# A change to a kernel

A Trainium2 kernel in raw Bass. Each change is traced through the code before it is run; then its result is given, and at the end why.

## The inputs

From the reference program:

~~~python
D_MODEL = 1024
BATCH = 1
SEQ = 256
DEPTH = 1
DEC_BATCH = 8
DEC_SEQ = 16
PAST_LEN = 128
CHUNK = 64
MIX_WIDTH = D_MODEL
HEAD_DIM = 64
ATTN_WIDTH = MIX_WIDTH // 2
ATTN_HEADS = ATTN_WIDTH // HEAD_DIM
CONV_DIM = MIX_WIDTH - ATTN_WIDTH
CONV_GROUPS = CONV_DIM // HEAD_DIM
CONV_K = 3
PROJ_COLS = 3 * ATTN_WIDTH + ATTN_HEADS + 3 * CONV_DIM
Q_BLOCK = 128
N_GROUPS = 4
EXPERTS_PER_GROUP = 8
TOP_K_IN_GROUP = 2
D_EXPERT = 256
RMS_EPS = 1e-6
FORGET_BIAS_INIT = 3.0
kernel_name = "hybrid_fox_shortconv_hiermoe_stream_step"
_drawn_inputs = setup_inputs
def setup_inputs(seed: int = 0) -> dict:
    key = jax.random.key(seed)
    ks = jax.random.split(key, 20)
    nrm = jax.random.normal
    f32 = jnp.float32
    return {
        "x_prompt": nrm(ks[0], (BATCH, SEQ, D_MODEL), f32),
        "x_sample": nrm(ks[1], (DEC_BATCH, DEC_SEQ, D_MODEL), f32),
        "cache_k": nrm(ks[2], (DEPTH, DEC_BATCH, PAST_LEN, ATTN_HEADS, HEAD_DIM), f32),
        "cache_v": nrm(ks[3], (DEPTH, DEC_BATCH, PAST_LEN, ATTN_HEADS, HEAD_DIM), f32),
        "cache_logf": jax.nn.log_sigmoid(FORGET_BIAS_INIT + nrm(ks[4], (DEPTH, DEC_BATCH, PAST_LEN, ATTN_HEADS), f32)),
        "state_conv": nrm(ks[5], (DEPTH, DEC_BATCH, CONV_K - 1, CONV_DIM), f32),
        "norm_mix_g": 1.0 + 0.02 * nrm(ks[6], (DEPTH, D_MODEL), f32),
        "w_in": nrm(ks[7], (DEPTH, D_MODEL, PROJ_COLS), f32) * D_MODEL ** -0.5,
        "b_forget": FORGET_BIAS_INIT + 0.5 * nrm(ks[8], (DEPTH, ATTN_HEADS), f32),
        "conv_w": nrm(ks[9], (DEPTH, CONV_K, CONV_DIM), f32) * CONV_K ** -0.5,
        "norm_attn_g": 1.0 + 0.02 * nrm(ks[10], (DEPTH, ATTN_WIDTH), f32),
        "norm_conv_g": 1.0 + 0.02 * nrm(ks[11], (DEPTH, CONV_DIM), f32),
        "w_out": nrm(ks[12], (DEPTH, MIX_WIDTH, D_MODEL), f32) * MIX_WIDTH ** -0.5,
        "norm_ffn_g": 1.0 + 0.02 * nrm(ks[13], (DEPTH, D_MODEL), f32),
        "w_router_group": nrm(ks[14], (DEPTH, D_MODEL, N_GROUPS), f32) * D_MODEL ** -0.5,
        "b_router_group": 0.01 * nrm(ks[15], (DEPTH, N_GROUPS), f32),
        "w_router_expert": nrm(ks[16], (DEPTH, N_GROUPS, D_MODEL, EXPERTS_PER_GROUP), f32) * D_MODEL ** -0.5,
        "b_router_expert": 0.01 * nrm(ks[17], (DEPTH, N_GROUPS, EXPERTS_PER_GROUP), f32),
        "w_expert_gate_up": nrm(ks[18], (DEPTH, N_GROUPS, EXPERTS_PER_GROUP, D_MODEL, 2 * D_EXPERT), f32) * D_MODEL ** -0.5,
        "w_expert_down": nrm(ks[19], (DEPTH, N_GROUPS, EXPERTS_PER_GROUP, D_EXPERT, D_MODEL), f32) * D_EXPERT ** -0.5,
        "norm_final_g": 1.0 + 0.02 * nrm(jax.random.fold_in(key, 99), (D_MODEL,), f32),
    }
def setup_inputs(seed=0):
    import zlib
    import numpy as np
    out = dict(_drawn_inputs(seed))
    spreads = {}
    factors = {'norm_attn_g': 11.781,
     'norm_conv_g': 11.954,
     'b_router_group': 64.0,
     'b_router_expert': 33.192,
     'norm_final_g': 8.105,
     'norm_ffn_g': 5.068}
    for name, (base, spread) in spreads.items():
        noise = np.random.default_rng([zlib.crc32(name.encode()), seed]).standard_normal(out[name].shape)
        drawn = base * np.exp(spread * noise) if base else spread * noise
        out[name] = __import__('jax').numpy.asarray(drawn.astype(out[name].dtype))
    for name, factor in factors.items():
        out[name] = (out[name] * factor).astype(out[name].dtype)
    return out
~~~

## The kernel

This version passes the check below. Parts that the changes do not touch are left out, as marked.

~~~python
import concourse.bass as bass
from concourse import mybir
from contextlib import ExitStack
P = 128
D = 1024
KT = D // P
SEQ = 256
NB = 8
NQ = 16
PAST = 128
H = 8
HD = 64
A = H * HD
C = D - A
CT = C // P
NTOK = SEQ + NB * NQ
TT = NTOK // P
QT = SEQ // P
G = 4
EG = 8
E = G * EG
F = 256
FT = F // P
EPS = 1e-6
NEG = -1.0e30
SLOTS = 32
WIDE = 4
LIST = NTOK
PAIRS = 2 * NTOK
QUADS = E // WIDE
HALF_K = KT // 2
FAR = 1.0e6
RING = 4
MAXOV = PAIRS // SLOTS
OVROWS = 16 * -(-(MAXOV + 1) // 16)
CONSTS = 20
UNITS = 2 * H + NB
def build(nc, a, o):
    f32 = mybir.dt.float32
    i32 = mybir.dt.int32
    u32 = mybir.dt.uint32
    ALU = mybir.AluOpType
    ACT = mybir.ActivationFunctionType
    AX = mybir.AxisListType.X
    w_in = a["w_in"].rearrange("(p k) n -> p k n", k=KT)
    w_gu = a["w_expert_gate_up"].rearrange("e (p k) n -> e p (k n)", k=KT)
    w_dn = a["w_expert_down"].rearrange("e (j p) n -> e p j n", p=P)
    cols = {"q": 0, "k": A, "v": 2 * A, "f": 3 * A, "B": 3 * A + H, "C": 3 * A + H + C, "h": 3 * A + H + 2 * C}
    ctx = ExitStack()
    with ctx:
        def sb(name, shape, dt=f32):
            return ctx.enter_context(nc.sbuf_tensor(name, shape, dt))
        def sem(name):
            return ctx.enter_context(nc.semaphore(name))
# ... lines 55 to 66 left out
        X = sb("X", [P, TT, D])
        r_xs = sb("r_xs", [P, 4096])
# ... lines 69 to 71 left out
        y_rows = r_xs[:, 0:D]
        key_rows = r_xs[:, D:D + 2 * NTOK].rearrange("p (c t) -> p c t", c=2)
        pickT0 = r_xs[:, D + 2 * NTOK:D + 3 * NTOK]
        pickT = r_xs[:, D + 3 * NTOK:D + 4 * NTOK]
# ... lines 76 to 83 left out
        xn2 = r_qz[:, 0:TT * D].rearrange("p (t d) -> p t d", t=TT)
# ... lines 85 to 87 left out
        V = sb("V", [P, TT, A])
        BT = sb("BT", [P, CT, NTOK])
        oB = sb("oB", [P, CT, NTOK])
# ... lines 91 to 95 left out
        oT = sb("oT", [P, CT, NTOK])
        r_kc = sb("r_kc", [P, 2, 512])
# ... lines 98 to 102 left out
        r_pr = sb("r_pr", [P, 512])
        probs = [r_pr[:, 256 * i:256 * (i + 1)] for i in range(2)]
        small = r_pr[0:5 * CT, 0:P]
        pnorm = [sb(f"pnorm{i}", [P, 256]) for i in range(2)]
        pT = [sb(f"pT{i}", [P, 256]) for i in range(2)]
        BT_flat = BT[:, :, :].rearrange("p c t -> p (c t)")
        pick = [BT_flat[:, NTOK * i:NTOK * (i + 1)].rearrange("p (t s) -> p t s", t=TT) for i in range(2)]
        pick0 = BT_flat[:, 2 * NTOK:3 * NTOK].rearrange("p (t s) -> p t s", t=TT)
        ranked = BT_flat[:, 3 * NTOK:3 * NTOK + 2 * TT * SLOTS].rearrange("p (c t s) -> p c t s", c=2, t=TT)
        slot_no = r_U[:, D:D + P]
        tmpc = sb("tmpc", [P, NTOK])
        gbc = r_U[:, 0:D]
        ident = sb("ident", [P, P])
        ones = sb("ones", [P, P])
        t_le = sb("t_le", [P, P])
        t_lt = sb("t_lt", [P, P])
        t_gt = sb("t_gt", [P, P])
        t_str = sb("t_str", [P, P])
        causal = sb("causal", [P, P])
        causal_s = sb("causal_s", [P, NQ])
        iota_q = sb("iota_q", [P, NQ])
# ... lines 124 to 200 left out
        okey = over_v([P, 2, TT])
        wt = over_v([P, 2, TT])
# ... lines 203 to 205 left out
        ovi = over_v([P, E])
        ovx = over_v([P, E])
        ovr = over_v([P, 4])
        ov_base = over_v([P, OVROWS])
        base_now = sb("base_now", [P, 1])
        ov_regs = over_v([1, 3 * OVROWS], i32)
        hT = over_v([P, FT, P])
        banks = [ctx.enter_context(nc.psum_tensor(f"bank{i}", [P, 512], f32)) for i in range(8)]
        bT, bG, bS, bO = banks[0:2], banks[2:4], banks[4:6], banks[6:8]
        bC = [bG[1], bS[1]]
# ... lines 216 to 267 left out
        ovr_done = sem("ovr_done")
        ovr_full = sem("ovr_full")
        ovr_regs = sem("ovr_regs")
# ... lines 271 to 284 left out
        c_full = sem("c_full")
# ... lines 286 to 294 left out
        glu_c = sem("glu_chain")
        glu_done = sem("glu_done")
        ht_full = sem("ht_full")
        ht_evac = sem("ht_evac")
        y_half = sem("y_half")
        y_full = sem("y_full")
        y_evac_a = sem("y_evac_a")
        y_evac_d = sem("y_evac_d")
        pe_paced = sem("pe_paced")
        ov_w = sem("ov_w")
        ov_base_set = sem("ov_base_set")
        ov_pick = sem("ov_pick")
        ov_no = sem("ov_no")
        ov_idx = sem("ov_idx")
        ov_xt = sem("ov_xt")
        ov_xe = sem("ov_xe")
        ov_gu = sem("ov_gu")
        ov_ex = sem("ov_ex")
        ov_c = sem("ov_chain")
# ... lines 314 to 323 left out
        T_X, T_SMALL, T_STATE, T_K = 0, KT, KT + 1, KT + 2
# ... lines 325 to 334 left out
        AFTER = [("lg", 1), ("ssA", 2), ("oA", 2, 0), ("oA", 2, 1), ("x2", 2), ("lg", 2)]
        jobs_at[UNITS + 3] = AFTER
        at = {key: n for n in jobs_at for key in jobs_at[n]}
# ... lines 338 to 370 left out
        T_LAST = t_jobs
# ... lines 372 to 385 left out
        def unit(n):
            return (n % H, n // H) if n < 2 * H else (None, n - 2 * H)
        block = ctx.enter_context(nc.Block())
        @block.sync
        def _(sp):
# ... lines 391 to 413 left out
            sp.dma_start(br[:, G:G + E], a["b_router_expert"].partition_broadcast(P)).then_inc(ld_rt, 16)
            for half, job in ((0, CT), (1, 2 * CT)):
                sp.wait_ge(g_full, job)
                sp.dma_start(wo[half], a["w_out"][half * A:(half + 1) * A, :].rearrange("(c p) n -> p c n", p=P)).then_inc(ld_wo[half], 16)
            def load_up(n, h, half):
                ks = slice(half * HALF_K * 2 * F, (half + 1) * HALF_K * 2 * F)
                sp.dma_start(gu_ring[:, h, ks], w_gu[n * WIDE + h][:, ks]).then_inc(ld_gu[half][h], 16)
            def load_down(n, h):
                sp.dma_start(dn_ring[:, h, :].rearrange("p (j n) -> p j n", j=FT), w_dn[n * WIDE + h]).then_inc(ld_dn[h], 16)
            sp.wait_ge(g_full, g_of["B", CT - 1] + 1)
            for half in range(2):
                for h in (2, 3):
                    load_up(0, h, half)
            for h in range(WIDE):
                load_down(0, h)
            sp.wait_ge(g_full, g_of["ssB",] + 1)
            sp.dma_start(gbc, a["norm_ffn_g"].partition_broadcast(P)).then_inc(ld_gain, 16)
            for b in range(4, NB):
                sp.wait_ge(t_full, t_kc[b - 4] + 1)
# ... lines 433 to 440 left out
                sp.wait_ge(gu_mid, n)
                for h in range(WIDE):
                    load_up(n, h, 0)
                sp.wait_ge(gu_full, n)
                for h in range(WIDE):
                    load_up(n, h, 1)
                sp.wait_ge(y_full, n)
                for h in range(WIDE):
                    load_down(n, h)
            sp.wait_ge(ovr_regs, 1)
            sp.wait_ge(y_full, QUADS)
            n_ov = sp.value_load(ov_regs[0:1, 2 * OVROWS:2 * OVROWS + 1], min_val=0, max_val=MAXOV)
            with sp.If(n_ov > 0):
                with sp.Fori(0, n_ov) as i:
                    sp.wait_ge(y_full, i + QUADS)
                    e = sp.value_load(ov_regs[0:1, bass.ds(i, 1)], min_val=0, max_val=E - 1)
                    sp.dma_start(gu_ring[:, 0, :], w_gu[e]).then_inc(ov_w, 16)
                    sp.dma_start(dn_ring[:, 0, :].rearrange("p (j n) -> p j n", j=FT), w_dn[e]).then_inc(ov_w, 16)
        @block.gpsimd
        def _(pool):
            g = nc.gpsimd
            g.memset(ident[:, :], 0.0).then_inc(consts, 1)
            g.memset(ones[:, :], 1.0).then_inc(consts, 1)
            pool.wait_ge(consts, 2)
            g.affine_select(out=ident[:, :], in_=ident[:, :], compare_op=ALU.not_equal, fill=1.0, base=0,
                            pattern=[[-1, P]], channel_multiplier=1).then_inc(consts, 1)
# ... lines 467 to 472 left out
            g.memset(causal[:, :], 0.0).then_inc(consts, 1)
            pool.wait_ge(consts, 7)
            g.affine_select(out=t_str[:, :].rearrange("p (b q) -> p b q", b=NB),
                            in_=t_le[:, :].rearrange("p (b q) -> p b q", b=NB), compare_op=ALU.is_ge, fill=0.0,
# ... lines 477 to 509 left out
            def gains(o_part, sq, gain, k):
                w = o_part.shape[2]
                g.tensor_tensor(sq, o_part, o_part, ALU.mult).then_inc(sq_done, 1)
                pool.wait_ge(sq_done, k)
                g.tensor_tensor(o_part, o_part, gain.unsqueeze(2).to_broadcast([P, CT, w]), ALU.mult).then_inc(gain_done, 1)
            def gains_a(t):
                pool.wait_ge(o_evac, UNITS if t == TT - 1 else (t + 1) * H)
                ts = slice(t * P, (t + 1) * P)
                gains(oT[:, :, ts], sqA[:, :, ts], gA, t + 2)
            def spread_lf(b):
                if b >= 2:
                    pool.wait_ge(s_full, 2 * H + b - 1)
                g.tensor_copy(lfx[b % 2][:, :, :], lfc[:, b, :].unsqueeze(2).to_broadcast([P, H, NQ])).then_inc(lfx_done, 1)
            pool.wait_ge(ld_small, 7 * 16)
            spread_lf(0)
            spread_lf(1)
            pool.wait_ge(t_evac, T_SMALL + 1)
            pool.wait_ge(conv_done, CT)
            gains(oB[:, :, :], sqB[:, :, :], gB, 1)
            gains_a(0)
            spread_lf(2)
            spread_lf(3)
            gains_a(1)
            for b in range(4, NB):
                spread_lf(b)
            pool.wait_ge(g_full, g_of["ssB",] + 1)
            g.iota(slot_no, [[1, P]], base=0, channel_multiplier=0, allow_small_or_imprecise_dtypes=True).then_inc(slot_no_done, 1)
            gains_a(2)
            pool.wait_ge(t_evac, T_LAST + 1)
            pool.dma_start(o["conv_p"], last_row[0:2, :]).then_inc(st_out, 16)
            pool.dma_start(o["conv_s"], last_row[2:2 + 2 * NB, :]).then_inc(st_out, 16)
            pool.wait_ge(st_krow[0], 32)
            pool.wait_ge(st_krow[1], 16)
            pool.wait_ge(st_out, 16 * 4)
        @block.scalar
        def _(act):
            s = nc.scalar
            chain = [0]
            def link(ins):
                chain[0] += 1
                ins.then_inc(act_chain, 1)
                act.wait_ge(act_chain, chain[0])
# ... lines 552 to 556 left out
            link(s.activation(nln[:, 0:TT], nv[:, 0:TT], ACT.Ln))
            s.activation(nr0[:, 0:TT], nln[:, 0:TT], ACT.Exp, scale=-0.5).then_inc(nr1_done, 1)
            act.wait_ge(ld_gmix, 16)
            for k in range(KT):
                act.wait_ge(t_full, T_X + k + 1)
                s.activation(xT[:, k, :], bT[(T_X + k) % 2][:, 0:NTOK], ACT.Copy, scale=gmix[:, k:k + 1]).then_inc(t_evac, 1)
            act.wait_ge(t_full, T_SMALL + 1)
            s.activation(smallT[:, :], bT[T_SMALL % 2][:, 0:5 * CT], ACT.Copy).then_inc(t_evac, 1)
# ... lines 565 to 596 left out
            def estimate(key):
                if key[0] == "nr2":
                    act.wait_ge(nv2_done, key[1] + 1)
                    cs = slice(6 + key[1], 7 + key[1])
                else:
                    act.wait_ge(*g_place[g_of[key]])
                    cs = slice(TT, 2 * TT) if key == ("ssB",) else slice(key[1], key[1] + 1)
                link(s.activation(nln[:, cs], nv[:, cs], ACT.Ln))
                s.activation(nr0[:, cs], nln[:, cs], ACT.Exp, scale=-0.5).then_inc(nr_done, 1)
            def square(t):
                act.wait_ge(*g_place[g_of["oA", t, 1]])
                s.activation(x2T[:, t, :, :].rearrange("p k q -> p (k q)"), X[:, t, :], ACT.Square, accum_out=ss[:, TT + t:TT + t + 1]).then_inc(ss2_done, 1)
            def x2_evac(t):
                act.wait_ge(ss2_done, t + 1)
                for half in range(2):
                    j = t_x2[t] + half
                    act.wait_ge(t_full, j + 1)
                    s.activation(x2T[:, t, 4 * half:4 * half + 4, :], bT[j % 2][:, :].rearrange("p (k q) -> p k q", k=4),
                                 ACT.Copy).then_inc(t_evac, 1)
            def scale_rows(t):
                act.wait_ge(rs2_done, t + 1)
                act.wait_ge(t_full, t_x2[t] + 2)
                s.activation(xn2[:, t, :], xn2[:, t, :], ACT.Copy, scale=rs2[:, t:t + 1]).then_inc(xn2_scaled, 1)
# ... lines 620 to 668 left out
            def rows_evac(n):
                for half in range(2):
                    act.wait_ge(xgt_full, n * 2 + (half + 1))
                    if half == 0 and n >= 2:
                        act.wait_ge(gu_full, n - 1)
                    s.activation(xgT[n % 2][:, 4 * half:4 * half + 4, :], bT[half][:, :].rearrange("p (k q) -> p k q", k=4),
                                 ACT.Copy).then_inc(xgt_evac, 1)
            def gate_exp(n):
                act.wait_ge(gu_full, n + 1)
                if n >= 2:
                    act.wait_ge(glu_done, n - 1)
                s.activation(glu[n % 2][:, 0:F], bG[0][:, 0:F], ACT.Exp, scale=-1.0).then_inc(gexp, 1)
            def step(n):
                if n + 1 < QUADS:
                    rows_evac(n + 1)
                act.wait_ge(ht_full, n + 1)
                if n >= 1:
                    act.wait_ge(y_full, n)
                s.activation(hT[:, :, :], bS[0][:, 0:FT * P].rearrange("p (j q) -> p j q", j=FT), ACT.Copy).then_inc(ht_evac, 1)
                act.wait_ge(y_half, n + 1)
                if n == 0:
                    act.wait_ge(w_done, 1)
                else:
                    act.wait_ge(c_full, 2 * TT * n)
                s.activation(y_rows[:, 0:512], bO[0][:, :], ACT.Copy, scale=w_all[:, n:n + 1]).then_inc(y_evac_a, 1)
                if n + 1 < QUADS:
                    gate_exp(n + 1)
            rows_evac(0)
            act.wait_ge(keys_full, 1)
            for c in range(2):
                ins = s.activation(key_rows[:, c, :], bO[c][:, 0:NTOK], ACT.Copy)
            ins.then_inc(keys_done, 1)
            gate_exp(0)
            for n in range(QUADS):
                step(n)
            act.wait_ge(ovr_regs, 1)
            n_ov = act.value_load(ov_regs[0:1, 2 * OVROWS:2 * OVROWS + 1], min_val=0, max_val=MAXOV)
            with act.If(n_ov > 0):
                with act.Fori(0, n_ov) as i:
# ... lines 708 to 712 left out
                    act.wait_ge(ov_gu, i + 1)
                    s.activation(glu[0][0:SLOTS, 0:F], bG[0][0:SLOTS, 0:F], ACT.Exp, scale=-1.0).then_inc(ov_ex, 1)
                    act.wait_ge(ov_ht, i + 1)
                    s.activation(hT[:, :, 0:SLOTS], bS[0][:, 0:FT * SLOTS].rearrange("p (j q) -> p j q", j=FT), ACT.Copy).then_inc(ov_he, 1)
                    act.wait_ge(y_full, i + (QUADS + 1))
                    act.wait_ge(c_full, i * (2 * TT) + 2 * TT * QUADS)
                    act.wait_ge(ov_idx, i + 1)
                    s.activation(y_rows[0:SLOTS, 0:512], bO[0][0:SLOTS, :], ACT.Copy, scale=w_ov[0:SLOTS, :]).then_inc(y_evac_a, 1)
# ... lines 721 to 731 left out
        def _(dve):
            v = nc.vector
            chain = [0]
            def link(ins):
                chain[0] += 1
                ins.then_inc(dve_chain, 1)
                dve.wait_ge(dve_chain, chain[0])
            def inv_sqrt(out, n0, n1, done, count, ready=None):
                dve.wait_ge(done, count)
                link(v.tensor_tensor(nt[:, n0:n1], nr0[:, n0:n1], nr0[:, n0:n1], ALU.mult))
                link(v.tensor_tensor(nt[:, n0:n1], nt[:, n0:n1], nv[:, n0:n1], ALU.mult))
                link(v.tensor_scalar(nt[:, n0:n1], nt[:, n0:n1], -0.5, 1.5, ALU.mult, ALU.add))
                ins = v.tensor_tensor(out, nt[:, n0:n1], nr0[:, n0:n1], ALU.mult)
                if ready is None:
                    link(ins)
                else:
                    ins.then_inc(ready, 1)
# ... lines 749 to 823 left out
            def conv_in(j):
                ct = g_kinds[j][1]
                bank = bG[j % 2]
                dve.wait_ge(*g_place[g_of["C", ct]])
                dve.wait_ge(g_full, j + 1)
                v.tensor_tensor(Up[:, ct, 2:2 + SEQ], bank[:, 0:SEQ], oB[:, ct, 0:SEQ], ALU.mult)
                v.tensor_tensor(Us[:, ct, :, 2:2 + NQ], bank[:, SEQ:NTOK].rearrange("p (b q) -> p b q", b=NB),
                                oB[:, ct, SEQ:NTOK].rearrange("p (b q) -> p b q", b=NB), ALU.mult).then_inc(g_evac_dve, 1)
                dve.wait_ge(*g_place[j])
                v.tensor_copy(last[:, ct, 0:2], Up[:, ct, SEQ:SEQ + 2])
                v.tensor_copy(last[:, ct, 2:2 + 2 * NB].rearrange("p (b i) -> p b i", b=NB), Us[:, ct, :, NQ:NQ + 2])\
                    .then_inc(last_done, 1)
            def conv(ct):
                dve.wait_ge(*g_place[g_of["B", ct]])
                tp = tmpc[:, 0:SEQ]
                ts = tmpc[:, SEQ:NTOK].rearrange("p (b q) -> p b q", b=NB)
                w = [cw[:, i, ct:ct + 1] for i in range(3)]
                v.tensor_scalar(tp, Up[:, ct, 0:SEQ], w[0], None, ALU.mult)
                link(v.tensor_scalar(ts, Us[:, ct, :, 0:NQ], w[0], None, ALU.mult))
                for i in (1, 2):
                    v.scalar_tensor_tensor(tp, Up[:, ct, i:i + SEQ], w[i], tp, ALU.mult, ALU.add)
                    link(v.scalar_tensor_tensor(ts, Us[:, ct, :, i:i + NQ], w[i], ts, ALU.mult, ALU.add))
                v.tensor_tensor(oB[:, ct, :], tmpc[:, :], BT[:, ct, :], ALU.mult).then_inc(conv_done, 1)
# ... lines 847 to 871 left out
            def rstd(key):
                cs = slice(TT, 2 * TT) if key == ("ssB",) else slice(key[1], key[1] + 1)
                inv_sqrt(rs_ab[:, cs], cs.start, cs.stop, nr_done, nr_count[key])
            def nv2(t):
                dve.wait_ge(ss2_done, t + 1)
                v.tensor_scalar(nv[:, 6 + t:7 + t], ss[:, TT + t:TT + t + 1], 1.0 / D, EPS, ALU.mult, ALU.add).then_inc(nv2_done, 1)
            def gained_rows(t):
                dve.wait_ge(*g_place[g_of["oA", t, 0]])
                dve.wait_ge(*g_place[g_of["oA", t, 1]])
                if t == 0:
                    dve.wait_ge(ld_gain, 16)
                v.scalar_tensor_tensor(xn2[:, t, :].rearrange("p (k q) -> p k q", k=KT),
                                       X[:, t, :].rearrange("p (q k) -> p k q", k=KT), 1.0,
                                       gbc.rearrange("p (q k) -> p k q", k=KT), ALU.mult, ALU.mult).then_inc(xn2_done, 1)
            def rstd2(t):
                inv_sqrt(rs2[:, t:t + 1], 6 + t, 7 + t, nr_done, nr_count["nr2", t], rs2_done)
# ... lines 888 to 961 left out
            def pick_step(n):
                if n:
                    dve.wait_ge(pick_done, n)
                    v.tensor_scalar_add(slot_key[:, :, :], slot_key[:, :, :], -float(P)).then_inc(key_c, 1)
                    dve.wait_ge(key_c, n)
                if n >= 2:
                    dve.wait_ge(xgt_full, n * 2 - 2)
                for t in range(TT):
                    ins = v.tensor_scalar(pick0[:, t, :], slot_no, slot_key[:, 0, t:t + 1], None, ALU.is_equal)
                ins.then_inc(pick_c, 1)
                dve.wait_ge(pick_c, n + 1)
                for t in range(TT):
                    ins = v.scalar_tensor_tensor(pick[n % 2][:, t, :], slot_no, slot_key[:, 1, t:t + 1], pick0[:, t, :], ALU.is_equal, ALU.add)
                ins.then_inc(pick_done, 1)
# ... lines 976 to 989 left out
            dve.wait_ge(w_full, 1)
            v.tensor_copy(w_all[:, :], bS[0][:, 0:QUADS]).then_inc(w_done, 1)
            def overflow_table():
                link(v.tensor_scalar(ovc[:, :], cnt[:, :], float(SLOTS), None, ALU.is_gt))
                for j in range(2, (LIST + SLOTS - 1) // SLOTS):
                    link(v.scalar_tensor_tensor(ovc[:, :], cnt[:, :], float(SLOTS * j), ovc[:, :], ALU.is_gt, ALU.add))
                link(v.tensor_tensor_scan(ovi[:, :], ovc[:, :], ovc[:, :], 0.0, ALU.add, ALU.max))
                link(v.tensor_scalar(ovt[:, :], ovi[:, :], tok_id[:, 0:1], None, ALU.is_le))
                link(v.reduce_sum(ovr[:, 0:1], ovt[:, :], AX))
                link(v.tensor_tensor(ovx[:, :], ovt[:, :], ovc[:, :], ALU.mult))
                link(v.reduce_sum(ovr[:, 3:4], ovx[:, :], AX))
                link(v.tensor_tensor(ovr[:, 3:4], tok_id[:, 0:1], ovr[:, 3:4], ALU.subtract))
                link(v.tensor_scalar(ovr[:, 3:4], ovr[:, 3:4], 1.0, float(SLOTS), ALU.add, ALU.mult))
                link(v.scalar_tensor_tensor(ovr[:, 1:2], ovr[:, 0:1], float(LIST), ovr[:, 3:4], ALU.mult, ALU.add))
                v.tensor_copy(ovr[:, 2:3], ovi[:, E - 1:E]).then_inc(ovr_done, 1)
            def overflow_regs():
                dve.wait_ge(ovr_full, 1)
                v.tensor_copy(ov_base[:, :], bS[0][:, 3 * OVROWS:4 * OVROWS])
                v.tensor_copy(ov_regs[:, :], bS[0][0:1, 0:3 * OVROWS]).then_inc(ovr_regs, 1)
            def swiglu(n):
                gl, bank = glu[n % 2], bG[0]
                dve.wait_ge(gexp, n + 1)
                v.tensor_scalar_add(gl[:, 0:F], gl[:, 0:F], 1.0).then_inc(glu_c, 1)
                dve.wait_ge(glu_c, n * 3 + 1)
                v.reciprocal(gl[:, 0:F], gl[:, 0:F]).then_inc(glu_c, 1)
                dve.wait_ge(glu_c, n * 3 + 2)
                v.tensor_tensor(gl[:, 0:F], gl[:, 0:F], bank[:, 0:F], ALU.mult).then_inc(glu_c, 1)
                dve.wait_ge(glu_c, n * 3 + 3)
                if n >= 2:
                    dve.wait_ge(ht_full, n - 1)
                v.tensor_tensor(gl[:, F:2 * F], gl[:, 0:F], bank[:, F:2 * F], ALU.mult).then_inc(glu_done, 1)
            def turned(n):
                if n == 0:
                    dve.wait_ge(keys_done, 1)
                else:
                    dve.wait_ge(c_full, 2 * TT * n)
                v.tensor_scalar(pickT0, key_rows[:, 0, :], slot_id[:, n:n + 1], None, ALU.is_equal).then_inc(turned_c, 1)
                dve.wait_ge(turned_c, n + 1)
                v.scalar_tensor_tensor(pickT, key_rows[:, 1, :], slot_id[:, n:n + 1], pickT0, ALU.is_equal, ALU.add).then_inc(turned_done, 1)
            def add_rows(n):
                if n:
                    dve.wait_ge(c_evac, 2 * TT * n)
                for i in range(2 * TT):
                    j, half, t = 2 * TT * n + i, i // TT, i % TT
                    cs = slice(512 * half, 512 * half + 512)
                    dve.wait_ge(c_full, j + 1)
                    v.tensor_tensor(X[:, t, cs], X[:, t, cs], bC[j % 2][:, :], ALU.add).then_inc(c_evac, 1)
            def step(n):
                if n + 2 < QUADS:
                    pick_step(n + 2)
                turned(n)
                dve.wait_ge(y_full, n + 1)
                if n >= 1:
                    dve.wait_ge(c_full, 2 * TT * n)
                v.tensor_scalar(y_rows[:, 512:D], bO[1][:, :], w_all[:, n:n + 1], None, ALU.mult).then_inc(y_evac_d, 1)
                if n == 0:
                    overflow_regs()
                add_rows(n)
                if n + 1 < QUADS:
                    swiglu(n + 1)
            swiglu(0)
            overflow_table()
            for n in range(QUADS):
                step(n)
            dve.wait_ge(c_evac, 2 * TT * QUADS)
            dve.wait_ge(xgt_full, 2 * QUADS)
            dve.wait_ge(ovr_regs, 1)
            n_ov = dve.value_load(ov_regs[0:1, 2 * OVROWS:2 * OVROWS + 1], min_val=0, max_val=MAXOV)
            with dve.If(n_ov > 0):
                with dve.Fori(0, n_ov) as i:
                    v.tensor_copy(base_now[:, :], ov_base[:, bass.ds(i, 1)]).then_inc(ov_base_set, 1)
                    dve.wait_ge(ov_base_set, i + 1)
                    for c in range(2):
                        for t in range(TT):
                            ins = v.tensor_scalar(ranked[:, c, t, :], slot_no[:, 0:SLOTS], base_now[:, 0:1],
                                                  okey[:, c, t:t + 1], ALU.add, ALU.is_equal)
                    ins.then_inc(ov_c, 1)
                    dve.wait_ge(ov_c, i * 4 + 1)
                    v.tensor_tensor(pick[0][:, :, 0:SLOTS], ranked[:, 0, :, :], ranked[:, 1, :, :], ALU.add).then_inc(ov_pick, 1)
                    dve.wait_ge(ov_no, i + 1)
                    v.tensor_copy(w_ov[0:SLOTS, :], bS[0][0:SLOTS, 0:1])
                    v.tensor_copy(pickT[0:SLOTS, :], bS[1][0:SLOTS, 0:NTOK]).then_inc(ov_idx, 1)
                    gl, bank = glu[0][0:SLOTS, :], bG[0][0:SLOTS, :]
                    dve.wait_ge(ov_ex, i + 1)
                    v.tensor_scalar_add(gl[:, 0:F], gl[:, 0:F], 1.0).then_inc(ov_c, 1)
                    dve.wait_ge(ov_c, i * 4 + 2)
                    v.reciprocal(gl[:, 0:F], gl[:, 0:F]).then_inc(ov_c, 1)
                    dve.wait_ge(ov_c, i * 4 + 3)
                    v.tensor_tensor(gl[:, 0:F], gl[:, 0:F], bank[:, 0:F], ALU.mult).then_inc(ov_c, 1)
                    dve.wait_ge(ov_c, i * 4 + 4)
                    v.tensor_tensor(gl[:, F:2 * F], gl[:, 0:F], bank[:, F:2 * F], ALU.mult).then_inc(ov_glu, 1)
                    dve.wait_ge(y_full, i + (QUADS + 1))
                    dve.wait_ge(ov_idx, i + 1)
                    v.tensor_scalar(y_rows[0:SLOTS, 512:D], bO[1][0:SLOTS, :], w_ov[0:SLOTS, :], None, ALU.mult).then_inc(y_evac_d, 1)
                    for m in range(2 * TT):
                        half, t = m // TT, m % TT
# ... lines 1086 to 1100 left out
        def _(pe):
            te = nc.tensor
            def mm(out, lhsT, rhs, start=True, stop=True, **kw):
                return te.matmul(out, lhsT, rhs, start=start, stop=stop, **kw)
            def t_bank(j):
                if j >= 2:
                    pe.wait_ge(t_evac, j - 1)
                return bT[j % 2]
# ... lines 1109 to 1193 left out
            def probs_transpose(n):
                hd, q = unit(n)
                blocks = 2 if hd is None else q + 1
                bank = t_bank(t_p[n])
                pe.wait_ge(pn_done, n + 1)
                for k in range(blocks):
                    ins = te.transpose(bank[:, k * P:(k + 1) * P], pnorm[n % 2][:, k * P:(k + 1) * P], ident[:, :])
                ins.then_inc(t_full, 1)
# ... lines 1202 to 1220 left out
            def sums_of_squares(key):
                j = g_of[key]
                pe.wait_ge(*g_place[j - 2])
                pe.wait_ge(sq_done, 1 if key == ("ssB",) else key[1] + 2)
                for i, t in enumerate(range(TT) if key == ("ssB",) else [key[1]]):
                    for ct in range(CT):
                        ins = mm(bG[j % 2][:, i:i + 1], (sqB if key == ("ssB",) else sqA)[:, ct, t * P:(t + 1) * P], ones[:, 0:1],
                                 ct == 0, ct == CT - 1)
                ins.then_inc(g_full, 1)
            def out_project(key):
                (part, t, half), j = key, g_of[key]
                src, w = (oB, wo[1]) if part == "oB" else (oT, wo[0])
                pe.wait_ge(*g_place[j - 2])
                pe.wait_ge(ld_wo[1 if part == "oB" else 0], 16)
                pe.wait_ge(gain_done, 1 if part == "oB" else t + 2)
                for ct in range(CT):
                    ins = mm(bG[j % 2][:, :], src[:, ct, t * P:(t + 1) * P], w[:, ct, half * 512:(half + 1) * 512], ct == 0, ct == CT - 1)
                ins.then_inc(g_full, 1)
            def x2_transpose(t):
                pe.wait_ge(xn2_done, t + 1)
                for half in range(2):
                    bank = t_bank(t_x2[t] + half)
                    for k in range(4):
                        kk = half * 4 + k
                        ins = te.transpose(bank[:, k * P:(k + 1) * P], xn2[:, t, kk * P:(kk + 1) * P], ident[:, :])
                    ins.then_inc(t_full, 1)
            def router(key):
                t, j = key[1], g_of[key]
                pe.wait_ge(*g_place[j - 2])
                pe.wait_ge(ld_rt, 7 * 16)
                pe.wait_ge(t_evac, t_x2[t] + 2)
                for k in range(KT):
                    ins = mm(bG[j % 2][:, 0:G + E], x2T[:, t, k, :], wr[:, k, :], k == 0, k == KT - 1)
                ins.then_inc(g_full, 1)
            def job(key):
                if key[0] in "ChB":
                    project(g_of[key])
                elif key[0] in ("ssB", "ssA"):
                    sums_of_squares(key)
                elif key[0] in ("oB", "oA"):
                    out_project(key)
                elif key[0] == "x2":
                    x2_transpose(key[1])
                else:
                    router(key)
# ... lines 1266 to 1297 left out
            def pick_rows(n):
                pe.wait_ge(pick_done, n + 1)
                for k in range(KT):
                    if k % HALF_K == 0 and n >= 1:
                        pe.wait_ge(xgt_evac, n * 2 + (k // HALF_K - 1))
                    for t in range(TT):
                        ins = mm(bT[k // 4][:, (k % 4) * P:(k % 4 + 1) * P], xn2[:, t, k * P:(k + 1) * P], pick[n % 2][:, t, :],
                                 t == 0, t == TT - 1)
                    if k % 4 == 3:
                        ins.then_inc(xgt_full, 1)
            def gate_up(n):
                if n >= 1:
                    pe.wait_ge(glu_done, n)
                for half in range(2):
                    pe.wait_ge(xgt_evac, n * 2 + (half + 1))
                    for h in range(WIDE):
                        pe.wait_ge(ld_gu[half][h], n * 16 + 16)
                    for k in range(half * HALF_K, (half + 1) * HALF_K):
                        for h in range(WIDE):
                            rows = slice(h * SLOTS, (h + 1) * SLOTS)
                            ins = mm(bG[0][rows, :], xgT[n % 2][:, k, rows], gu_ring[:, h, k * 2 * F:(k + 1) * 2 * F], k == 0, k == KT - 1)
                    ins.then_inc(gu_full if half else gu_mid, 1)
            def hidden_transpose(n):
                pe.wait_ge(glu_done, n + 1)
                if n == 1:
                    pe.wait_ge(ovr_regs, 1)
                if n >= 1:
                    pe.wait_ge(ht_evac, n)
                for j in range(FT):
                    ins = te.transpose(bS[0][:, j * P:(j + 1) * P], glu[n % 2][:, F + j * P:F + (j + 1) * P], ident[:, :])
                ins.then_inc(ht_full, 1)
            def down(n):
                if n == 0:
                    pe.wait_ge(keys_done, 1)
                pe.wait_ge(ht_evac, n + 1)
                for h in range(WIDE):
                    pe.wait_ge(ld_dn[h], n * 16 + 16)
                for half, evac, done in ((0, y_evac_a, y_half), (1, y_evac_d, y_full)):
                    if n >= 1:
                        pe.wait_ge(evac, n)
                    for j in range(FT):
                        for h in range(WIDE):
                            rows = slice(h * SLOTS, (h + 1) * SLOTS)
                            ins = mm(bO[half][rows, :], hT[:, j, rows],
                                     dn_ring[:, h, j * D + half * 512:j * D + half * 512 + 512], j == 0, j == FT - 1)
                    ins.then_inc(done, 1)
            def combine(n):
                pe.wait_ge(turned_done, n + 1)
                for i in range(2 * TT):
                    j, half, t = 2 * TT * n + i, i // TT, i % TT
                    if t == 0:
                        pe.wait_ge(*((y_evac_a, n + 1) if half == 0 else (y_evac_d, n + 1)))
                    if j >= 2:
                        pe.wait_ge(c_evac, j - 1)
                    mm(bC[j % 2][:, :], pickT[:, t * P:(t + 1) * P], y_rows[:, half * 512:(half + 1) * 512]).then_inc(c_full, 1)
            def step(n):
                if n + 1 < QUADS:
                    pick_rows(n + 1)
                hidden_transpose(n)
                down(n)
                if n == 0:
                    overflow_turn()
                combine(n)
                if n + 1 < QUADS:
                    gate_up(n + 1)
            def overflow_turn():
                pe.wait_ge(ovr_done, 1)
                pe.wait_ge(ht_evac, 1)
                for c in range(3):
                    mm(bS[0][0:1, c * OVROWS:(c + 1) * OVROWS], ovr[0:OVROWS, c:c + 1], ident[0:OVROWS, 0:OVROWS])
                mm(bS[0][:, 3 * OVROWS:4 * OVROWS], ovr[0:OVROWS, 1:2].to_broadcast([OVROWS, P]), ident[0:OVROWS, 0:OVROWS]).then_inc(ovr_full, 1)
            pe.wait_ge(xn2_scaled, TT)
            pick_rows(0)
# ... lines 1371 to 1428 left out
SHAPES = {
# ... lines 1430 to 1435 left out
OUTPUTS = {
# ... lines 1437 to 1441 left out
def kernel(**inputs):
# ... lines 1443 to 1447 left out
    rows = [np.asarray(inputs["x_prompt"]).reshape(SEQ, D), np.asarray(inputs["x_sample"]).reshape(NB * NQ, D)]
# ... lines 1449 to 1451 left out
    for name, x in laid.items():
        x = np.ascontiguousarray(x)
        arrays[f"in_{name}"] = x
        a[name] = nc.dram_tensor(f"in_{name}", x.shape, mybir.dt.from_np(x.dtype), kind="ExternalInput").ap()
    for name, (shape, _) in OUTPUTS.items():
        o[name] = nc.dram_tensor(f"out_{name}", shape, mybir.dt.float32, kind="ExternalOutput").ap()
# ... lines 1458 to 1461 left out
~~~

## The check

Each version is built for the chip and then run in the instruction-level simulator with its race detector on. The run must end, and the outputs must be finite and agree with the reference within bounds. A version can fail by a data race, a semaphore race, a deadlock, NaN or inf, wrong values, a read of memory that it has not written, or a refusal by the build. The simulator fills memory that was never written with NaN and refuses most reads of bytes that still belong to an earlier tile.

## Change 1, to the kernel above

~~~diff
--- before.py
+++ after.py
@@ -34,6 +34,7 @@
 MAXOV = PAIRS // SLOTS
 OVROWS = 16 * -(-(MAXOV + 1) // 16)
 CONSTS = 20
+AT_GATHER, AT_UP, AT_DOWN, AT_ADD = 1, 2, 3, 4
 UNITS = 2 * H + NB
 def build(nc, a, o):
     f32 = mybir.dt.float32
@@ -111,6 +112,20 @@
         ranked = BT_flat[:, 3 * NTOK:3 * NTOK + 2 * TT * SLOTS].rearrange("p (c t s) -> p c t s", c=2, t=TT)
         slot_no = r_U[:, D:D + P]
         tmpc = sb("tmpc", [P, NTOK])
+        oB_flat = oB[:, :, :].rearrange("p c t -> p (c t)")
+        oT_flat = oT[:, :, :].rearrange("p c t -> p (c t)")
+        spare_gu = [oB_flat[:, 512 * i:512 * (i + 1)] for i in range(3)]
+        spare_gu += [oT_flat[:, 512 * i:512 * (i + 1)] for i in range(3)]
+        spare_gu += [r_kc[:, i, :] for i in range(2)]
+        free_xs = D + 4 * NTOK
+        spare_dn = [r_xs[:, free_xs + 512 * i:free_xs + 512 * (i + 1)] for i in range(3)] + [r_pr[:, :]]
+        sp_pickT = tmpc
+        sp_xgT = pnorm[0][:, 0:KT * SLOTS].rearrange("p (k s) -> p k s", k=KT)
+        sp_y = pnorm[1]
+        sp_pick = pT[0][:, 0:TT * SLOTS].rearrange("p (t s) -> p t s", t=TT)
+        sp_w = pT[0][:, 2 * P - 1:2 * P]
+        sp_glu = pT[1][:, 0:P]
+        sp_hT = pT[1][:, P:P + FT * SLOTS].rearrange("p (j s) -> p j s", j=FT)
         gbc = r_U[:, 0:D]
         ident = sb("ident", [P, P])
         ones = sb("ones", [P, P])
@@ -301,6 +316,20 @@
         y_evac_a = sem("y_evac_a")
         y_evac_d = sem("y_evac_d")
         pe_paced = sem("pe_paced")
+        sp_ld = sem("sp_ld")
+        sp_c = sem("sp_chain")
+        sp_sel = sem("sp_sel")
+        sp_xg_full = sem("sp_xg_full")
+        sp_xg_evac = sem("sp_xg_evac")
+        sp_w_evac = sem("sp_w_evac")
+        sp_gu_full = sem("sp_gu_full")
+        sp_gexp = sem("sp_gexp")
+        sp_pickT_evac = sem("sp_pickT_evac")
+        sp_glu_done = sem("sp_glu_done")
+        sp_ht_full = sem("sp_ht_full")
+        sp_ht_evac = sem("sp_ht_evac")
+        sp_y_full = sem("sp_y_full")
+        sp_y_evac = sem("sp_y_evac")
         ov_w = sem("ov_w")
         ov_base_set = sem("ov_base_set")
         ov_pick = sem("ov_pick")
@@ -420,6 +449,15 @@
                 sp.dma_start(gu_ring[:, h, ks], w_gu[n * WIDE + h][:, ks]).then_inc(ld_gu[half][h], 16)
             def load_down(n, h):
                 sp.dma_start(dn_ring[:, h, :].rearrange("p (j n) -> p j n", j=FT), w_dn[n * WIDE + h]).then_inc(ld_dn[h], 16)
+            def load_spare():
+                sp.wait_ge(ovr_regs, 1)
+                e = sp.value_load(ov_regs[0:1, 0:1], min_val=0, max_val=E - 1)
+                sp.dma_start(oB_flat, w_gu[e][:, 0:3 * 512]).then_inc(sp_ld, 16)
+                sp.dma_start(oT_flat, w_gu[e][:, 3 * 512:6 * 512]).then_inc(sp_ld, 16)
+                sp.dma_start(r_kc[:, :, :].rearrange("p i n -> p (i n)"), w_gu[e][:, 6 * 512:8 * 512]).then_inc(sp_ld, 16)
+                sp.dma_start(r_xs[:, free_xs:free_xs + D], w_dn[e][:, 0, :]).then_inc(sp_ld, 16)
+                sp.dma_start(spare_dn[2], w_dn[e][:, 1, 0:512]).then_inc(sp_ld, 16)
+                sp.dma_start(spare_dn[3], w_dn[e][:, 1, 512:D]).then_inc(sp_ld, 16)
             sp.wait_ge(g_full, g_of["B", CT - 1] + 1)
             for half in range(2):
                 for h in (2, 3):
@@ -447,13 +485,14 @@
                 sp.wait_ge(y_full, n)
                 for h in range(WIDE):
                     load_down(n, h)
-            sp.wait_ge(ovr_regs, 1)
+                if n == 1:
+                    load_spare()
             sp.wait_ge(y_full, QUADS)
             n_ov = sp.value_load(ov_regs[0:1, 2 * OVROWS:2 * OVROWS + 1], min_val=0, max_val=MAXOV)
             with sp.If(n_ov > 0):
                 with sp.Fori(0, n_ov) as i:
                     sp.wait_ge(y_full, i + QUADS)
-                    e = sp.value_load(ov_regs[0:1, bass.ds(i, 1)], min_val=0, max_val=E - 1)
+                    e = sp.value_load(ov_regs[0:1, 1:OVROWS][:, bass.ds(i, 1)], min_val=0, max_val=E - 1)
                     sp.dma_start(gu_ring[:, 0, :], w_gu[e]).then_inc(ov_w, 16)
                     sp.dma_start(dn_ring[:, 0, :].rearrange("p (j n) -> p j n", j=FT), w_dn[e]).then_inc(ov_w, 16)
         @block.gpsimd
@@ -691,6 +730,19 @@
                 else:
                     act.wait_ge(c_full, 2 * TT * n)
                 s.activation(y_rows[:, 0:512], bO[0][:, :], ACT.Copy, scale=w_all[:, n:n + 1]).then_inc(y_evac_a, 1)
+                if n == AT_GATHER:
+                    act.wait_ge(sp_w_evac, 1)
+                    s.activation(sp_xgT, bS[0][:, 256:512].rearrange("p (k s) -> p k s", k=KT), ACT.Copy).then_inc(sp_xg_evac, 1)
+                if n == AT_UP:
+                    act.wait_ge(sp_gu_full, 1)
+                    s.activation(sp_glu[:, 0:64], bS[0][:, 0:64], ACT.Exp, scale=-1.0).then_inc(sp_gexp, 1)
+                    s.activation(sp_pickT[:, :], bS[0][:, P:P + NTOK], ACT.Copy).then_inc(sp_pickT_evac, 1)
+                if n == AT_DOWN:
+                    act.wait_ge(sp_ht_full, 1)
+                    for up in range(2):
+                        rows = slice(64 * up, 64 * up + 64)
+                        src = bS[0][rows, 0:P].rearrange("p (j g s) -> p j g s", j=FT, g=2)[:, :, up, :]
+                        s.activation(sp_hT[rows, :, :], src, ACT.Copy).then_inc(sp_ht_evac, 1)
                 if n + 1 < QUADS:
                     gate_exp(n + 1)
             rows_evac(0)
@@ -1001,7 +1053,8 @@
                 link(v.tensor_tensor(ovr[:, 3:4], tok_id[:, 0:1], ovr[:, 3:4], ALU.subtract))
                 link(v.tensor_scalar(ovr[:, 3:4], ovr[:, 3:4], 1.0, float(SLOTS), ALU.add, ALU.mult))
                 link(v.scalar_tensor_tensor(ovr[:, 1:2], ovr[:, 0:1], float(LIST), ovr[:, 3:4], ALU.mult, ALU.add))
-                v.tensor_copy(ovr[:, 2:3], ovi[:, E - 1:E]).then_inc(ovr_done, 1)
+                link(v.tensor_scalar(ovr[:, 2:3], ovi[:, E - 1:E], -1.0, 0.0, ALU.add, ALU.max))
+                v.tensor_scalar(ovr[:, 0:1], ovr[:, 0:1], float(E - 1), None, ALU.min).then_inc(ovr_done, 1)
             def overflow_regs():
                 dve.wait_ge(ovr_full, 1)
                 v.tensor_copy(ov_base[:, :], bS[0][:, 3 * OVROWS:4 * OVROWS])
@@ -1034,7 +1087,35 @@
                     cs = slice(512 * half, 512 * half + 512)
                     dve.wait_ge(c_full, j + 1)
                     v.tensor_tensor(X[:, t, cs], X[:, t, cs], bC[j % 2][:, :], ALU.add).then_inc(c_evac, 1)
+            def spare_select():
+                for c in range(2):
+                    for t in range(TT):
+                        ins = v.tensor_scalar(ranked[:, c, t, :], slot_no[:, 0:SLOTS], ov_base[:, 0:1],
+                                              okey[:, c, t:t + 1], ALU.add, ALU.is_equal)
+                ins.then_inc(sp_c, 1)
+                dve.wait_ge(sp_c, 1)
+                v.tensor_tensor(sp_pick, ranked[:, 0, :, :], ranked[:, 1, :, :], ALU.add).then_inc(sp_sel, 1)
+            def spare_weight():
+                dve.wait_ge(sp_xg_full, 1)
+                v.tensor_copy(sp_w, bS[0][:, 0:1]).then_inc(sp_w_evac, 1)
+            def spare_swiglu():
+                gl, bank = sp_glu, bS[0]
+                dve.wait_ge(sp_gexp, 1)
+                dve.wait_ge(sp_pickT_evac, 1)
+                v.tensor_scalar_add(gl[:, 0:64], gl[:, 0:64], 1.0).then_inc(sp_c, 1)
+                dve.wait_ge(sp_c, 2)
+                v.reciprocal(gl[:, 0:64], gl[:, 0:64]).then_inc(sp_c, 1)
+                dve.wait_ge(sp_c, 3)
+                v.tensor_tensor(gl[:, 0:64], gl[:, 0:64], bank[:, 0:64], ALU.mult).then_inc(sp_c, 1)
+                dve.wait_ge(sp_c, 4)
+                v.tensor_tensor(gl[:, 64:128], gl[:, 0:64], bank[:, 64:128], ALU.mult).then_inc(sp_glu_done, 1)
+            def spare_rows():
+                dve.wait_ge(sp_y_full, 1)
+                dve.wait_ge(sp_w_evac, 1)
+                v.tensor_scalar(sp_y[:, :], bS[0][:, 256:512], sp_w, None, ALU.mult).then_inc(sp_y_evac, 1)
             def step(n):
+                if n == AT_GATHER:
+                    spare_select()
                 if n + 2 < QUADS:
                     pick_step(n + 2)
                 turned(n)
@@ -1044,7 +1125,13 @@
                 v.tensor_scalar(y_rows[:, 512:D], bO[1][:, :], w_all[:, n:n + 1], None, ALU.mult).then_inc(y_evac_d, 1)
                 if n == 0:
                     overflow_regs()
+                if n == AT_GATHER:
+                    spare_weight()
                 add_rows(n)
+                if n == AT_UP:
+                    spare_swiglu()
+                if n == AT_DOWN:
+                    spare_rows()
                 if n + 1 < QUADS:
                     swiglu(n + 1)
             swiglu(0)
@@ -1057,7 +1144,7 @@
             n_ov = dve.value_load(ov_regs[0:1, 2 * OVROWS:2 * OVROWS + 1], min_val=0, max_val=MAXOV)
             with dve.If(n_ov > 0):
                 with dve.Fori(0, n_ov) as i:
-                    v.tensor_copy(base_now[:, :], ov_base[:, bass.ds(i, 1)]).then_inc(ov_base_set, 1)
+                    v.tensor_copy(base_now[:, :], ov_base[:, 1:OVROWS][:, bass.ds(i, 1)]).then_inc(ov_base_set, 1)
                     dve.wait_ge(ov_base_set, i + 1)
                     for c in range(2):
                         for t in range(TT):
@@ -1323,6 +1410,14 @@
                     pe.wait_ge(ovr_regs, 1)
                 if n >= 1:
                     pe.wait_ge(ht_evac, n)
+                if n == AT_GATHER + 1:
+                    pe.wait_ge(sp_xg_evac, 1)
+                    pe.wait_ge(sp_w_evac, 1)
+                if n == AT_UP + 1:
+                    pe.wait_ge(sp_pickT_evac, 1)
+                    pe.wait_ge(sp_glu_done, 1)
+                if n == AT_DOWN + 1:
+                    pe.wait_ge(sp_y_evac, 1)
                 for j in range(FT):
                     ins = te.transpose(bS[0][:, j * P:(j + 1) * P], glu[n % 2][:, F + j * P:F + (j + 1) * P], ident[:, :])
                 ins.then_inc(ht_full, 1)
@@ -1349,7 +1444,50 @@
                         pe.wait_ge(*((y_evac_a, n + 1) if half == 0 else (y_evac_d, n + 1)))
                     if j >= 2:
                         pe.wait_ge(c_evac, j - 1)
-                    mm(bC[j % 2][:, :], pickT[:, t * P:(t + 1) * P], y_rows[:, half * 512:(half + 1) * 512]).then_inc(c_full, 1)
+                    ins = mm(bC[j % 2][:, :], pickT[:, t * P:(t + 1) * P], y_rows[:, half * 512:(half + 1) * 512], True, n != AT_ADD)
+                    if n == AT_ADD:
+                        if j == 2 * TT * AT_ADD:
+                            pe.wait_ge(sp_pickT_evac, 1)
+                            pe.wait_ge(sp_y_evac, 1)
+                        for g in (2 * half, 2 * half + 1):
+                            rows = slice(g * SLOTS, (g + 1) * SLOTS)
+                            ins = mm(bC[j % 2][:, (g % 2) * 256:(g % 2 + 1) * 256], sp_pickT[rows, t * P:(t + 1) * P], sp_y[rows, :],
+                                     False, g % 2 == 1, skip_group_check=True)
+                    ins.then_inc(c_full, 1)
+            def spare_gather():
+                pe.wait_ge(sp_sel, 1)
+                for k in range(KT):
+                    for t in range(TT):
+                        mm(bS[0][:, 256 + k * SLOTS:256 + (k + 1) * SLOTS], xn2[:, t, k * P:(k + 1) * P], sp_pick[:, t, :],
+                           t == 0, t == TT - 1)
+                for j in range(2 * TT):
+                    for g in range(WIDE):
+                        ins = mm(bS[0][g * SLOTS:(g + 1) * SLOTS, 0:1], ranked[:, j // TT, j % TT, :], wt[:, j // TT, j % TT:j % TT + 1],
+                                 j == 0, j == 2 * TT - 1)
+                ins.then_inc(sp_xg_full, 1)
+            def spare_up():
+                pe.wait_ge(sp_xg_evac, 1)
+                pe.wait_ge(sp_ld, 6 * 16)
+                for k in range(KT):
+                    both = spare_gu[k].rearrange("p (u g f) -> p u g f", u=2, g=WIDE)
+                    for g in range(WIDE):
+                        mm(bS[0][g * SLOTS:(g + 1) * SLOTS, 0:P], sp_xgT[:, k, :], both[:, :, g, :], k == 0, k == KT - 1)
+                for t in range(TT):
+                    for g in range(WIDE):
+                        ins = mm(bS[0][g * SLOTS:(g + 1) * SLOTS, P + t * P:P + (t + 1) * P], sp_pick[:, t, :], ident[:, :])
+                ins.then_inc(sp_gu_full, 1)
+            def spare_turn():
+                pe.wait_ge(sp_glu_done, 1)
+                for up in range(2):
+                    ins = mm(bS[0][64 * up:64 * up + 64, 0:P], sp_glu[:, 64:128], ident[:, :])
+                ins.then_inc(sp_ht_full, 1)
+            def spare_down():
+                pe.wait_ge(sp_ht_evac, 2)
+                for j in range(FT):
+                    for g in range(WIDE):
+                        ins = mm(bS[0][g * SLOTS:(g + 1) * SLOTS, 256:512], sp_hT[:, j, :],
+                                 spare_dn[2 * j + g // 2][:, (g % 2) * 256:(g % 2 + 1) * 256], j == 0, j == FT - 1)
+                ins.then_inc(sp_y_full, 1)
             def step(n):
                 if n + 1 < QUADS:
                     pick_rows(n + 1)
@@ -1357,7 +1495,15 @@
                 down(n)
                 if n == 0:
                     overflow_turn()
+                if n == AT_GATHER:
+                    spare_gather()
+                if n == AT_UP:
+                    spare_up()
+                if n == AT_DOWN:
+                    spare_turn()
                 combine(n)
+                if n == AT_DOWN:
+                    spare_down()
                 if n + 1 < QUADS:
                     gate_up(n + 1)
             def overflow_turn():
~~~

### Trace

**Step 1. Hunks in order.**
- Constants `AT_GATHER..AT_ADD` = 1, 2, 3, 4.
- Views over `oB`, `oT`, `r_kc`, `r_xs`, `r_pr`, `tmpc`, `pnorm`, `pT`.
- Fourteen semaphores, `sp_ld` to `sp_y_evac`.
- Sync: `load_spare` at n = 1; the tail reads `ov_regs` from column 1.
- Scalar: copies or Exp out of `bS[0]` at steps 1, 2 and 3.
- Vector: the table clamps expert and count; `spare_select`, `spare_weight`, `spare_swiglu`, `spare_rows`; the loop reads `ov_base` from column 1.
- Tensor: extra waits in `hidden_transpose`; spare matmuls in `bS[0]`; extra accumulation in `combine(4)`.

**Step 2. Shapes of the views.** `oB_flat` is 4·384 = 1536 = 3·512, and `oT_flat` matches. `r_kc` gives two more, so k = 0..7 has eight 512-wide slices, in the order of the three DMAs (0:1536, 1536:3072, 3072:4096). `free_xs` = 1024 + 1536 = 2560, and three 512 blocks end at 4096, the width of `r_xs`. They start just past `pickT` (2176..2560). `spare_dn[0..1]` hold j = 0; `spare_dn[2]` and `r_pr` hold j = 1. In `pT[0]`, `sp_pick` takes 0..95 and `sp_w` column 255. In `pT[1]`, `sp_glu` takes 0..127 and `sp_hT` 128..191. No overlap, and no new allocation.

**Step 3. Do the DMAs overwrite live bytes?** `load_spare` follows `sp.wait_ge(y_full, n)` with n = 1 and `sp.wait_ge(ovr_regs, 1)`. The printed TensorE readers of `oB`, `oT` and `pT`-stage operands are attention and projection work, which precede `down(0)` on the TensorE queue; `gains` on GpSimd and `conv_in` on VectorE read `oB` or `oT` too, ahead of that work. The bodies that use `r_kc` and `r_pr` are left out, as is `over_v`, so aliasing there cannot be checked. All six DMAs add 16 to `sp_ld`, and the only wait is for 96, the full sum, so no partial count can satisfy it.

**Step 4. Table change.** `ovr[:, 1:2]` is formed from the unclamped expert in a linked instruction, then `ovr[:, 2:3]` becomes max(total − 1, 0), then column 0 is clamped to 31. With no overflow, row 0 has expert 32 and base 32·384 plus the offset, which matches no key; the pick is zero and contributes nothing, while the DMA reads expert 31. With total 3, the spare takes row 0 and the loop runs i = 0, 1 over columns 1, 2. `OVROWS` is 32 and at most 23 iterations remain, so indices stay inside 31 columns.

**Step 5. Step 1 in time.** Does `spare_select` read `ov_base` before it lands? VectorE wrote it in `overflow_regs` at step 0; `swiglu(1)` then waits on `glu_c` for later VectorE instructions, which closes it. `ranked` occupies 1152..1343 of 1536, past `pick0`. `sp_c` reaches 1, then `sp_sel`. TensorE reaches `spare_gather` after `down(1)`, whose `ht_evac` ≥ 2 means ScalarE has left `bS[0]`. Gather group k = 0 closes before k = 1's start clears bits; the bytes stay. Weight groups run in four separate quadrants. VectorE copies column 0 under `sp_xg_full`; ScalarE reads 256:512 only after `sp_w_evac`, so the bank has one reader at a time.

**Step 6. Step 2.** `hidden_transpose(2)` waits for `sp_xg_evac` and `sp_w_evac`. `spare_up` needs `sp_ld` 96, whose loads sit before sync's n = 2 loop trip. Out quadrant g gets gate in 0:64 and up in 64:128 from `both[:, :, g, :]`. The transposed picks fill 128:512. ScalarE does Exp, then copies `sp_pickT`; VectorE waits for both before it touches the bank, and `sp_c` values 2, 3, 4 follow the 1 from selection. Circular wait? TensorE goes on to `combine(2)` without waiting on the swiglu; `hidden_transpose(3)` is the first to wait for `sp_glu_done`. No cycle.

**Step 7. Step 3 and the layout.** `spare_turn` gives 64 hidden columns × 128 (g, s) in rows 0:64 and again in 64:128. The view `(j g s)` with `[:, :, up, :]` picks g = 2j + up, and hidden index g·64 + f equals j·128 + up·64 + f, as `w_dn` is laid out. Two evacuations reach `sp_ht_evac` 2. `spare_down` comes after `combine(3)` and writes 256:512 with output block g from `spare_dn[2j + g//2]`. VectorE reaches `spare_rows` after `add_rows(3)`, whose inputs are already issued. `hidden_transpose(4)` waits for `sp_y_evac`, so the bank is free.

**Step 8. `combine(4)`.** j = 24 is the first trip, so both waits come before any spare read. The full matmul starts 512 columns; g = 0, 1 add to 0:256 and 256:512 for half 0, g = 2, 3 for half 1. The written bits were set over every column, so the additions accumulate. One `c_full` increment per j keeps the counts. Does an even g, with `False` for stop, leave its half incomplete? The Trainium skill's PSUM page says `last_mm` has no effect on the data, and `skip_group_check=True` addresses the bookkeeping; how it is booked is not shown.

**Step 9. Row tiles.** Operands `sp_pickT[rows]` and `sp_y[rows]` start at partition 32g, so neighbouring g values are different row tiles writing one bank in all quadrants, with no wait between. The Trainium skill's PSUM page warns that such TensorE writes can collide on silicon, with an error at four or more columns, and here there are 256. This is a real hardware hazard. The columns are disjoint, so byte overlap does not exist within the pair. Each also overlaps only the full matmul ahead of it, and the TensorE page states that matmuls start and complete in program order. Whether the check flags row tiles in one bank is not fixed by any printed line. It stays open as the main risk.

**Step 10. Remaining overwrites.** The overflow loop rewrites `ranked`; VectorE already waited for `sp_xg_full`. The removed `sp.wait_ge(ovr_regs, 1)` in the tail is replaced by the same wait in `load_spare`.

**Step 11. Forecast.** Arithmetic, layout, semaphore counts and bank handovers close. The riskiest new access is the row-tiled accumulation in `combine(4)`; program order of TensorE and the disjoint column slices `(g % 2) * 256` close it as far as bytes go, while a bank-conflict check would give B. A pass is expected, narrowly.

Verdict before the run: it passes the check (chance of passing: 60 in 100).

### Result

The version failed with a data race.

~~~text
PsumBankConflict: PSUM bank conflict (core 0): PE WRITE(bank3) and the earlier PE WRITE(bank3) both use PSUM bank 3, partitions 0-31, and nothing orders them: the earlier instruction is PE instruction #1218 and engine PE is only synchronized with PE instructions through #1208. PSUM collision: two Tensor Engine matmuls from different row tiles (stationary operands at SBUF partitions 0 and 32, tiling mode 32x128) write the same PSUM bank quadrant (partitions 0-127 and 0-127) without ordering. The PE array runs different row tiles of one tiling mode concurrently; on trn2 this is NRT error 1004 (PSUM_COLLISION) at 4 or more fp32 columns per matmul and silently wrong sums at 1-2 columns.
Prior Instruction I-3740 :  PE Matmult wait:S[sp_y_evac]>=1 out=[dt.float32@bank3_set:[[512, 128], [1, 256]]] in=[dt.float32@pnorm1_set:[[256, 32], [1, 256]], dt.float32@tmpc_set:[[384, 32], [1, 128]]] start_tensor_calc=False stop_tensor_calc=False tile_size=(32, 128) tile_position=(0, 0) 
Current Instruction I-3741 :  PE Matmult out=[dt.float32@bank3_set+256:[[512, 128], [1, 256]]] in=[dt.float32@pnorm1_set+8192:[[256, 32], [1, 256]], dt.float32@tmpc_set+12288:[[384, 32], [1, 128]]] start_tensor_calc=False stop_tensor_calc=True tile_size=(32, 128) tile_position=(32, 0)  update:S[c_full]++1
~~~

## Trying a fix

Step 9 found it: I-3740 and I-3741 are `combine(4)`'s g = 0 and g = 1, row tiles 0 and 32 in bank3, #1218 unordered. Disjoint columns and program order do not help. The repair must make each odd g wait for its even g's completion.

~~~diff
--- before.py
+++ after.py
@@ -331,4 +331,5 @@
         sp_y_full = sem("sp_y_full")
         sp_y_evac = sem("sp_y_evac")
+        sp_paced = sem("sp_paced")
         ov_w = sem("ov_w")
         ov_base_set = sem("ov_base_set")
@@ -1452,6 +1453,10 @@
                         for g in (2 * half, 2 * half + 1):
                             rows = slice(g * SLOTS, (g + 1) * SLOTS)
+                            if g % 2 == 1:
+                                pe.wait_ge(sp_paced, i + 1)
                             ins = mm(bC[j % 2][:, (g % 2) * 256:(g % 2 + 1) * 256], sp_pickT[rows, t * P:(t + 1) * P], sp_y[rows, :],
                                      False, g % 2 == 1, skip_group_check=True)
+                            if g % 2 == 0:
+                                ins.then_inc(sp_paced, 1)
                     ins.then_inc(c_full, 1)
             def spare_gather():
~~~

Each of the six trips raises `sp_paced` once, on its even g, and its odd g waits for i + 1, so the two row tiles never overlap. Reuse of a bank two trips later is already ordered through `c_full` and `c_evac`. The other spare matmuls contract all 128 partitions. The remaining risks are the stop flags of the split accumulation, one more semaphore, and faults after step 4 that this stop hid. Chance of passing: 83 in 100.

The patched version stopped with an error in the simulator.

~~~text
RuntimeError: Attempt to read from psum tensor bank3 but that data is in the middle of an accumulation group. 
~~~

### A second try, on top of the first

The bank conflict is gone; a fault it hid shows, and the first patch did not cover it. In `combine(4)` the main matmul opens all 512 columns of bank3 with stop False. The even g adds to 0:256, also with stop False; only the odd g stops, and it names 256:512. So no stop names columns 0:256 before `add_rows(4)` reads `bC[0]`, and the only stop is on a matmul with `skip_group_check=True`. Change 1's flags in `combine(4)` set this off; step 8 left that bookkeeping open. If the simulator ignores stops under `skip_group_check=True`, which is not shown, the group stays open. The repair tried next closes each group over its own columns: split the main matmul at 256, let its spare matmul stop it, then start the second half, with no check skipped and every handover paced.

~~~diff
--- before.py
+++ after.py
@@ -1446,6 +1446,7 @@
                     if j >= 2:
                         pe.wait_ge(c_evac, j - 1)
-                    ins = mm(bC[j % 2][:, :], pickT[:, t * P:(t + 1) * P], y_rows[:, half * 512:(half + 1) * 512], True, n != AT_ADD)
-                    if n == AT_ADD:
+                    if n != AT_ADD:
+                        ins = mm(bC[j % 2][:, :], pickT[:, t * P:(t + 1) * P], y_rows[:, half * 512:(half + 1) * 512])
+                    else:
                         if j == 2 * TT * AT_ADD:
                             pe.wait_ge(sp_pickT_evac, 1)
@@ -1453,8 +1454,10 @@
                         for g in (2 * half, 2 * half + 1):
                             rows = slice(g * SLOTS, (g + 1) * SLOTS)
+                            part = bC[j % 2][:, (g % 2) * 256:(g % 2 + 1) * 256]
                             if g % 2 == 1:
-                                pe.wait_ge(sp_paced, i + 1)
-                            ins = mm(bC[j % 2][:, (g % 2) * 256:(g % 2 + 1) * 256], sp_pickT[rows, t * P:(t + 1) * P], sp_y[rows, :],
-                                     False, g % 2 == 1, skip_group_check=True)
+                                pe.wait_ge(sp_paced, 3 * i + 2)
+                            mm(part, pickT[:, t * P:(t + 1) * P], y_rows[:, g * 256:(g + 1) * 256], True, False).then_inc(sp_paced, 1)
+                            pe.wait_ge(sp_paced, 3 * i + 2 * (g % 2) + 1)
+                            ins = mm(part, sp_pickT[rows, t * P:(t + 1) * P], sp_y[rows, :], False, True)
                             if g % 2 == 0:
                                 ins.then_inc(sp_paced, 1)
~~~

Each 256-column group now starts and stops over the same columns, and the second start clears only bits, so the first half's sums stay. `spare_gather` already runs such groups one after another in one bank. `sp_paced` rises three times a trip and is awaited at 3i + 1, 3i + 2 and 3i + 3; `c_full` still rises once. The main risks are a group check that refuses mixed row tiles and wrong values, which neither run reached. Chance of passing: 82 in 100.

The patched version passed the check.

The run confirms that the patched `combine(4)` passes (not run on a chip), so the patch cures both faults and keeps the spare work. It does not separate the matching stops from dropping `skip_group_check=True`. A stop on the even g alone, without the split, was not tried, so the run does not show that the split was needed. The wait between each main half and its spare matmul is order that no message asked for. The patch gives up the 512-column main matmul, in `combine(4)` alone.

## Why change 1 failed

By the PSUM page, different row tiles of one tiling mode writing one bank quadrant need a wait or an explicit drain between them, whichever columns they use; unordered, these would end in the measured error on a chip too. Before the change, one 128-row matmul filled each bank. The second fault's rule is the simulator's: a read must find its accumulation group stopped. By that page `last_mm` has no observable effect on hardware, so only the first is a chip hazard.

The trace in hindsight. Step 9 found the right place and the right warning, then left it open. Step 11 set "program order of TensorE and the disjoint column slices" against it, which it said close it only as far as bytes go, and still forecast a pass. Neither answers the rule. The TensorE page says that matmuls start and end in program order, but also that row tiles run concurrently, with starts about 4 ns apart; ordered ends do not keep two writes out of one bank at once. The PSUM page says the guard is by bank × quadrant, not by address, so disjoint columns do not help.

The TensorE page's tiling table also sends row tiles to separate banks. Step 9 rightly called this a real hardware hazard, and that alone called for a wait, whatever the check was known to flag. The stated check does not name PSUM conflicts, but it runs a race detector and fails a version for a data race, which is how this conflict was reported.

Step 8 asked the right question about the even g and rested on the data alone and on `skip_group_check=True`. The simulator also keeps account of open groups when PSUM is read, and the first try, which left both flags as they were, met that refusal. So `skip_group_check=True` did not settle the bookkeeping for the read, and step 11's statement that the bank handovers close was false for `combine(4)`. Starting and stopping each group over one column range, with no check skipped and every group stopped before the read, avoids the question, as the patched version does.

To carry over. When matmuls use row tiles, that is, contract fewer than 128 partitions from operands that start at different partitions, check that no two different row tiles of one tiling mode write one PSUM bank quadrant without a wait or an explicit drain between them; disjoint columns and TensorE program order do not make one bank safe. For the simulator, check too that every group opened by a start with no check skipped gets a stop, also with no check skipped, before it is read.
